# A change to a kernel

A Trainium2 kernel in raw Bass. Each change is traced through the code before it is run; then its result is given, and at the end why.

## The inputs

From the reference program:

~~~python
D_MODEL = 1024
BATCH = 1
SEQ = 1024
DEPTH = 2
ML_HEADS = 4
ML_DK = 64
ML_DV = 128
ML_CHUNK = 64
CONV_K = 4
GLA_HEADS = 4
GLA_DK = 64
GLA_DV = 128
GLA_CHUNK = 64
GLA_LOWRANK = 16
GLA_TAU = 16.0
ML_QK_W = ML_HEADS * ML_DK
ML_V_W = ML_HEADS * ML_DV
GLA_QK_W = GLA_HEADS * GLA_DK
GLA_V_W = GLA_HEADS * GLA_DV
AB_SPLITS = (2 * ML_QK_W, ML_V_W, ML_V_W, ML_HEADS, ML_HEADS, GLA_QK_W, GLA_QK_W, GLA_V_W, GLA_V_W, GLA_LOWRANK)
AB_IN = sum(AB_SPLITS)
AB_OUT = ML_V_W + GLA_V_W
SWA_Q_HEADS = 16
SWA_KV_HEADS = 2
SWA_HEAD_DIM = 64
SWA_GROUP = SWA_Q_HEADS // SWA_KV_HEADS
WINDOW = 128
ROT_DIM = SWA_HEAD_DIM // 4
ROPE_THETA = 500000.0
QKV_W = (SWA_Q_HEADS + 2 * SWA_KV_HEADS) * SWA_HEAD_DIM
N_GROUPS = 4
EXPERTS_PER_GROUP = 8
N_EXPERTS = N_GROUPS * EXPERTS_PER_GROUP
TOP_K = 2
D_FF_EXPERT = 512
MOE_BLOCK = 128
EPS = 1e-6
kernel_name = "hybrid_mlstm_gla_swa_hmoe"
F32 = jnp.float32
~~~

The reference program's inputs, by name, type and shape:

~~~text
x: float32 [1, 1024, 1024]
positions: int32 [1, 1024]
mix_norm: float32 [2, 1024]
ffn_norm: float32 [2, 1024]
final_norm: float32 [1024]
ab_w_in: float32 [1, 1024, 3096]
ab_conv_w: float32 [1, 4, 512]
ab_conv_b: float32 [1, 512]
ml_igate_b: float32 [1, 4]
ml_fgate_b: float32 [1, 4]
ml_head_norm: float32 [1, 512]
gla_w_lr_up: float32 [1, 16, 256]
gla_gate_b: float32 [1, 256]
gla_head_norm: float32 [1, 512]
ab_w_out: float32 [1, 1024, 1024]
swa_w_qkv: float32 [1, 1024, 1280]
swa_b_qkv: float32 [1, 1280]
swa_sinks: float32 [1, 16]
swa_w_o: float32 [1, 1024, 1024]
swa_b_o: float32 [1, 1024]
router_group_w: float32 [2, 1024, 4]
router_group_b: float32 [2, 4]
router_expert_w: float32 [2, 1024, 32]
router_expert_b: float32 [2, 32]
expert_w_gate: float32 [2, 32, 1024, 512]
expert_w_up: float32 [2, 32, 1024, 512]
expert_w_down: float32 [2, 32, 512, 1024]
~~~

## The kernel

This version passes the check below. Parts that the changes do not touch are left out, as marked.

~~~python
from contextlib import ExitStack
import concourse.bass as bass
from concourse import mybir
F32 = mybir.dt.float32
F32R = mybir.dt.float32r
I32 = mybir.dt.int32
U32 = mybir.dt.uint32
ALU = mybir.AluOpType
ACT = mybir.ActivationFunctionType
AX = mybir.AxisListType
ds = bass.ds
P = 128
BANK = 512
# ... lines 14 to 20 left out
Q_HEADS, KV_HEADS, HEAD_DIM, WINDOW = 16, 2, 64, 128
# ... lines 22 to 67 left out
        self.both, self.before = (exact[:, at:at + 128].rearrange("p (t e) -> p t e", t=4) for at in (768, 896))
# ... lines 69 to 91 left out
        last = v.tensor_scalar(R.before[:, 0], R.hot[:, 0, 0], 0.0, None, ALU.mult)
    else:
        last = v.tensor_tensor(R.before[:, t % 4], R.before[:, (t - 1) % 4].bitcast(F32), R.both[:, (t - 1) % 4].bitcast(F32), ALU.add)
# ... lines 95 to 111 left out
        last = v.scalar_tensor_tensor(R.block_hot[:, k], bc(c["iota"][:, 0:LEVELS], 2, N_EXPERTS), R.level[:, k:k + 1], bc(R.valued[:, k], 1, LEVELS), ALU.is_equal, ALU.mult)
# ... lines 113 to 120 left out
        last = mm(entered, R.slot_hot[:, k], R.block_hot[:, k].rearrange("p l n -> p (l n)"), start=(k == 0), stop=(k == 1))
# ... lines 122 to 153 left out
def experts(nc, keeper, c, A, layer, R, logits, weight, u_rows, y_rows, raw, raw_ready, over, after, ahead):
# ... lines 155 to 159 left out
    with ExitStack() as ctx:
# ... lines 161 to 171 left out
        (last_hi, last_lo), hot = split_tensor(mem, "last", [P, 1024]), mem.sb("hot", [P, 8, P], F32R)
# ... lines 173 to 254 left out
        def tensor(pe):
            pe.sem_inc(unit_done, SPLIT)
            pe.sem_inc(hid_turned_s, 1)
            def turn_x(e, j, pair):
                pe.wait_ge(gathered[j], 16 * pair + 16)
                for k in range(8):
                    last = nc.tensor.transpose(x_turned[:, k], x_rows[j][:, k * P:(k + 1) * P], c["ident"][:])
# ... lines 262 to 287 left out
            def turn_hid(e):
                pe.wait_ge(hid_ready, e + 2)
                for k in range(4):
                    last = nc.tensor.transpose(hid_turned[:, k], hid[:, k * P:(k + 1) * P], c["ident"][:])
# ... lines 292 to 300 left out
            for k in range(24):
                nc.tensor.transpose(x_turned[:, k % 4], c["ident"][:], c["ident"][:])
            pe.wait_ge(gathered[0], 16)
            for half in range(2):
                for k in range(4 * half, 4 * half + 4):
                    last = nc.tensor.transpose(x_turned[:, k], x_rows[0][:, k * P:(k + 1) * P], c["ident"][:])
# ... lines 307 to 328 left out
            for k in range(14):
                nc.tensor.transpose(x_turned[:, k % 4], c["ident"][:], c["ident"][:])
            down_of(E - 1, (last_pair, 6))
        def scalar(act):
            def make_hi(unit):
                act.wait_ge(raw_ready[raw_slot(unit)], loaded_count(unit))
                act.wait_ge(unit_done, number(unit) + 1)
                nc.scalar.activation(split[split_slot(unit)][0][:], raw[raw_slot(unit)][:], ACT.Copy).then_inc(hi_ready, 1)
            def x_high(e):
                act.wait_ge(x_turned_s, e + 1)
                nc.scalar.activation(x_hi[:], x_turned[:], ACT.Copy).then_inc(x_hi_s, 1)
# ... lines 340 to 343 left out
            def hid_high(e):
                act.wait_ge(hid_turned_s, e + 2)
                nc.scalar.activation(hid_hi[:], hid_turned[:], ACT.Copy).then_inc(hid_hi_s, 1)
            def copy_y(e, j, down_unit):
                act.wait_ge(unit_done, done_count(down_unit))
                act.wait_ge(y_free, e + 1)
                nc.scalar.activation(y[j][:], y_out[:], ACT.Copy).then_inc(y_copied, 1)
# ... lines 351 to 354 left out
            for half, (turned, done) in enumerate(((first_turned, first_hi), (x_turned_s, x_hi_s))):
                act.wait_ge(turned, 1)
                nc.scalar.activation(x_hi[:, 4 * half:4 * half + 4], x_turned[:, 4 * half:4 * half + 4], ACT.Copy).then_inc(done, 1)
# ... lines 358 to 387 left out
            for cols in row_halves:
                nc.scalar.activation(last_hi[:, cols], y_out[:, cols], ACT.Copy, scale=w_slot[:] if weighted else 1.0).then_inc(last_hi_made, 1)
# ... lines 390 to 392 left out
        def vector(dve):
# ... lines 394 to 441 left out
            if weighted:
                dve.drain()
                v.tensor_tensor(last_parts[:].rearrange("p (t n) -> p t n", t=8), bc(c["ident"][:], 1, 8), bc(w_last[:], 2, P), ALU.mult)\
# ... lines 445 to 486 left out
        def until_last_rows(engine, halves=2):
# ... lines 488 to 509 left out
def experts_over(nc, keeper, c, A, layer, R, u_rows, y_rows):
# ... lines 511 to 514 left out
    with ExitStack() as ctx:
# ... lines 516 to 527 left out
        def each_block(engine, body, first=None, last=None):
# ... lines 529 to 565 left out
        def tensor(pe):
            pe.sem_inc(s["y_made"], 1)
            def body(b, e):
                pe.wait_ge(s["gathered"], 16 * b + 16)
                for k in range(8):
                    last = nc.tensor.transpose(x_turned[:, k], x_rows[:, k * P:(k + 1) * P], c["ident"][:])
# ... lines 572 to 579 left out
                for k in range(4):
                    last = nc.tensor.transpose(hid_turned[:, k], hid[:, k * P:(k + 1) * P], c["ident"][:])
# ... lines 582 to 589 left out
        def scalar(act):
            def body(b, e):
# ... lines 592 to 595 left out
                nc.scalar.activation(y[:], y_out[:], ACT.Copy).then_inc(s["y_copied"], 1)
# ... lines 597 to 646 left out
def make_constants(nc, mem, A):
    c = {}
    for name, shape, dt in (
        ("ident", [P, P], F32), ("tri", [P, P], F32), ("tri_strict", [P, P], F32R), ("ones_exact", [P, P], F32R),
# ... lines 651 to 682 left out
def fill_patterns(nc, c, pool, router):
    for name, value in (("ident", 0.0), ("eps", EPS), ("ones_exact", 1.0), ("tri", 1.0), ("tri_gla", 1.0 / GLA_TAU),
# ... lines 685 to 691 left out
    for name, (pattern, step), op, fill in (
        ("ident", down, ALU.not_equal, 1.0), ("tri", up, ALU.is_ge, 0.0),
# ... lines 694 to 704 left out
    nc.gpsimd.tensor_tensor(c["tri_strict"][:], c["tri"][:], c["ident"][:], ALU.subtract)
# ... lines 706 to 712 left out
def layer0(nc, c, A, h, row_loads, const_loads, logits, router, gate_rows, u_rows, R, raw_ring, ring_ready, ahead):
    T, SLOTS, RAW, UNITS = 8, 3, 3, 9
    with ExitStack() as ctx:
# ... lines 716 to 772 left out
        bank = lambda n: pairs[n // 2][:, (n % 2) * BANK:(n % 2 + 1) * BANK]
# ... lines 774 to 791 left out
        names = ("rows_ready", "consts_ready", "filled", "by_channel_turned", "by_channel_made", "small_ready", "small_split", "rooted", "rows_made", "turned_u",
# ... lines 793 to 796 left out
                 "scored", "prob_made", "prob_turned", "prob_copied", "att_masked", "k_end_made", "k_turned", "k_rows_made", "k_end_copied",
                 "states_made", "s_odd_made", "s_even_made", "ml_made", "comb_made", "state_made", "gla_made", "gla_copied",
                 "ml_scaled", "shifts_made", "spread_done", "rstd_made", "rows_scaled", "rows_gated", "w_hi_made", "w_lo_made", "gain_ready", "router_ready",
                 "o_turned", "o_hi_made", "o_lo_made", "o_made", "h_made", "h_rooted", "r_rows_made", "r_turned", "r_cols_made", "r_done",
# ... lines 801 to 809 left out
        GATES, VALUES, N, GROUPS = 16, 32, 48, 24
# ... lines 811 to 814 left out
        with nc.Block() as block:
            @block.sync
            def _(sp):
# ... lines 818 to 867 left out
                for t in range(T):
# ... lines 869 to 877 left out
                    if t + 3 == T:
                        sp.wait_ge(s["gla_made"], T)
                        sp.wait_ge(s["prob_made"], T)
# ... lines 881 to 939 left out
            def _(pe):
                mm = nc.tensor.matmul
                pe.wait_ge(s["filled"], 1)
                def early_turns(n):
                    for k in range(n):
                        nc.tensor.transpose(bank(3)[:, (k % 4) * P:(k % 4 + 1) * P], c["ident"][:], c["ident"][:])
                def turn_x(t):
# ... lines 947 to 950 left out
                    for k in range(8):
                        last = nc.tensor.transpose(x_turned[t % 2][:, k], rows[t % 2][:, k * P:(k + 1) * P], c["ident"][:])
# ... lines 953 to 994 left out
                def turn_if():
                    pe.wait_ge(s["small_copied"], 4)
                    rows_ = slice(IF_HIGH, IF_LOW + 8)
                    for t in range(T):
                        last = nc.tensor.transpose(if_turned[:, t], small_cols[rows_, span(t)], c["ident"][rows_, rows_])
# ... lines 1000 to 1011 left out
                def spread_r(t):
# ... lines 1013 to 1015 left out
                    for head in range(4):
                        last = nc.tensor.transpose(bank(6 + t % 2)[:, span(head)], bc(r[:, t, head], 1, P), c["ident"][:])
# ... lines 1018 to 1034 left out
                def scores(t):
# ... lines 1036 to 1049 left out
                    last.then_inc(s["scored"], 1)
                def turn_keys(t):
# ... lines 1052 to 1056 left out
                    for a in range(2):
                        nc.tensor.transpose(C_[:, a * P:(a + 1) * P], qk[:, 2 + a, span(t)], c["ident"][:])
                    for a in range(2):
                        last = nc.tensor.transpose(C_[:, 256 + a * P:256 + (a + 1) * P], k_end[t % 2][:, a], c["ident"][:])
                    last.then_inc(s["k_turned"], 1)
                def turn_prob(t):
                    pe.wait_ge(s["prob_made"], t + 1)
                    pe.wait_ge(s["k_end_copied"], t + 1)
                    for j in range(4):
                        last = nc.tensor.transpose(C_[:, j * P:(j + 1) * P], prob[:, j * P:(j + 1) * P], c["ident"][:])
                    last.then_inc(s["prob_turned"], 1)
# ... lines 1068 to 1121 left out
                def turn_out(u, half):
# ... lines 1123 to 1138 left out
                    for k in range(4 * half, 4 * half + 4):
                        last = nc.tensor.transpose(out_bank(u, half)[:, (k % 4) * P:(k % 4 + 1) * P], h[:, u, k * P:(k + 1) * P], c["ident"][:])
# ... lines 1141 to 1161 left out
                def turn_rows(u, half):
# ... lines 1163 to 1172 left out
                    for k in range(4 * half, 4 * half + 4):
                        last = nc.tensor.transpose(row_bank(u, half)[:, (k % 4) * P:(k % 4 + 1) * P], h[:, u, k * P:(k + 1) * P], c["ident"][:])
# ... lines 1175 to 1249 left out
                def idle_turns(n):
                    for k in range(n):
                        nc.tensor.transpose(ODD[:, (k % 4) * P:(k % 4 + 1) * P], c["ident"][:], c["ident"][:])
# ... lines 1253 to 1291 left out
                nc.tensor.transpose(bank(0)[:, 0:60], channel_rows, c["ident"][0:60, 0:60]).then_inc(s["by_channel_turned"], 1)
# ... lines 1293 to 1332 left out
            def _(act):
# ... lines 1334 to 1342 left out
                def u_high(t):
                    act.wait_ge(s["turned_u"], t + 1)
                    a.activation(u_hi[:, t], x_turned[t % 2], ACT.Copy).then_inc(s["u_hi_made"], 1)
                def unit_high(i):
# ... lines 1347 to 1354 left out
                    a.activation(unit_hi[:, place(i)], raw[i % RAW][:], ACT.Copy, scale=c["mix_gain0"][:, i % 8:i % 8 + 1]).then_inc(s["unit_hi_made"], 1)
                def copy_small(half):
# ... lines 1357 to 1360 left out
                    for rows_ in (slice(0, LR_LOW + LOWRANK), slice(IF_HIGH, IF_LOW + 8)):
                        a.activation(small_cols[rows_, half * BANK:(half + 1) * BANK], x[rows_], ACT.Copy).then_inc(s["small_copied"], 1)
# ... lines 1363 to 1450 left out
                def copy_k_end(t):
# ... lines 1452 to 1454 left out
                    a.activation(k_end_rows[:], C_[:, 256:512], ACT.Copy).then_inc(s["k_end_copied"], 1)
                def copy_prob(t):
                    act.wait_ge(s["prob_turned"], t + 1)
                    if t >= 1:
                        act.wait_ge(s["ml_made"], t)
                    a.activation(prob_t[:], C_, ACT.Copy).then_inc(s["prob_copied"], 1)
                def w_high(k):
                    act.wait_ge(w_ready[k], 16)
                    a.activation(w_hi[:, k], w_raw[:, k], ACT.Copy, scale=c["y_gain"][:, k:k + 1]).then_inc(s["w_hi_made"], 1)
                def scale_ml(t):
                    act.wait_ge(s["comb_made"], t + 1)
                    for head in range(4):
                        x = value(t, 0, head * DV, (head + 1) * DV)
                        last = a.activation(x, x, ACT.Copy, scale=inv[:, t, head:head + 1], accum_out=mean[:, t, head:head + 1])
                    last.then_inc(s["ml_scaled"], 1)
                    act.drain()
                def copy_gla(t):
                    act.wait_ge(s["gla_made"], t + 1)
                    a.activation(value(t, 1, 0, BANK).rearrange("p (a o d) -> p o a d", a=2, o=2), gla_out, ACT.Copy).then_inc(s["gla_copied"], 1)
# ... lines 1474 to 1484 left out
                def scale_outputs(t):
                    act.wait_ge(s["rstd_made"], t + 1)
                    for mixer in range(2):
                        for head in range(4):
# ... lines 1489 to 1491 left out
                            else:
                                last = a.activation(x, x, ACT.Copy, scale=factor)
                    last.then_inc(s["rows_scaled"], 1)
                def out_high(u, half):
                    act.wait_ge(s["o_turned"], 2 * u + half + 1)
                    if half == (u >= MIXED) and u >= 1:
                        act.wait_ge(s["o_made"], 2 * u)
                    a.activation(o_hi[:, 4 * half:4 * half + 4], chunks(out_bank(u, half)), ACT.Copy).then_inc(s["o_hi_made"], 1)
# ... lines 1500 to 1504 left out
                def router_cols(u, half):
# ... lines 1506 to 1508 left out
                    a.activation(r_cols[:, 4 * half:4 * half + 4], chunks(row_bank(u, half)), ACT.Copy).then_inc(s["r_cols_made"], 1)
                def scale_last_rows():
# ... lines 1511 to 1513 left out
                    a.activation(rows_b, rows_b, ACT.Copy, scale=scale[:, T - 1:T]).then_inc(s["last_rows_scaled"], 1)
                copy_k_end(0)
                for t in range(T):
                    u, w = t - 2, t - 3
                    copy_prob(t)
                    if u >= 0:
                        out_high(u, 0)
                        out_high(u, 1)
# ... lines 1522 to 1545 left out
                out_high(T - 2, 0)
                out_high(T - 2, 1)
# ... lines 1548 to 1551 left out
                out_high(T - 1, 0)
                out_high(T - 1, 1)
# ... lines 1554 to 1560 left out
                for u in range(2):
                    act.wait_ge(ring_ready[u], 16)
                    a.activation(ahead.w_hi[u][:], raw_ring[u][:], ACT.Copy).then_inc(ahead.hi_ready, 1)
            @block.vector
            def _(dve):
# ... lines 1566 to 1738 left out
                def probabilities(t):
                    dve.wait_ge(s["scored"], t + 1)
                    dve.wait_ge(s["shift_made"], t + 1)
                    if t >= 1:
                        dve.wait_ge(s["prob_turned"], t)
# ... lines 1744 to 1746 left out
                    last.then_inc(s["prob_made"], 1)
# ... lines 1748 to 1797 left out
                def out_low(u, half):
                    part = slice(4 * half, 4 * half + 4)
                    dve.wait_ge(s["o_hi_made"], 2 * u + half + 1)
# ... lines 1801 to 1940 left out
def layer1(nc, keeper, before, c, A, h, weight, y_rows, logits, router, u_rows, R, raw_ring, ring_ready, S, ahead):
    n_q, n_kv, half = Q_HEADS * HEAD_DIM, KV_HEADS * HEAD_DIM, ROT // 2
    n_qk, n_heads = n_q + n_kv, Q_HEADS + KV_HEADS
    GROUPS, PER, T = 4, 4, 8
    LAST = GROUPS * T
    OUT = PER * HEAD_DIM
    W_O_HIGH_AT = {1: (0, 1), 2: (2, 3), 3: (4, 5), 4: (6, 7)}
    W_O_LOW_AT = {1: (0,), 2: (2,), 3: (4,), 4: (6,)}
    with ExitStack() as ctx:
# ... lines 1950 to 1952 left out
            first.sb("before", [P, 5 * 2048])
# ... lines 1954 to 1956 left out
            first.sb("before", [P, 4 * 2048])
# ... lines 1958 to 1985 left out
        cos, sin = (turning[:, (2 * n_heads + j * T) * half:(2 * n_heads + (j + 1) * T) * half].rearrange("p (t n) -> p t n", n=half) for j in range(2))
        half_sin, ang, turns = (mem.sb(x, [P, T, half]) for x in ("half_sin", "ang", "turns"))
        positions, pos = mem.sb("positions", [P, T], I32), mem.sb("pos", [P, T])
        root, scale, neg_sinks = mem.sb("root", [P, T]), mem.sb("scale", [P, T]), mem.sb("neg_sinks", [P, Q_HEADS])
        top, neg_top, total, sink_part = ([mem.sb(f"{x}{j}", [P, PER]) for j in range(3)] for x in ("top", "neg_top", "total", "sink_part"))
        newton = mem.sb("newton", [P, 1])
        inv = [mem.sb(f"inv{j}", [P, PER]) for j in range(3)]
        R.scratch(work[6][:], split_work[6][:], turning[:, 0:384])
        chunks = lambda x: x.rearrange("p (k n) -> p k n", k=8)
        heads4 = lambda x: x.rearrange("p (h b n) -> p h b n", h=PER, b=2)
        by_head = lambda x: x.rearrange("p (h n) -> p h n", h=PER)
        kv_high = [x.rearrange("p (k n) -> p k n", k=4) for x in (kv_first[:], split_work[1][:])]
        kv_hi, kv_lo = lambda k: kv_high[k // 4][:, k % 4], lambda k: kv_low[:, k]
        u_hi, u_lo = ([chunks(split_work[first + 2 * j][:]) for j in range(2)] for first in (3, 4))
        q_cols, prob_t = [chunks(work[j][:]) for j in range(2)], work[2][:]
        masked = [work[3][:, 0:BANK], work[3][:, BANK:], work[4][:, 0:BANK]]
        turned_at = lambda G: turned[:, PER * (G % 2):PER * (G % 2 + 1)]
        r_rows = [q[:, t + 2, 0:1024] for t in range(5)] + [raw_ring[4][:, 0:1024], late[:, 1], late[:, 2]]
        r_cols = chunks(bias_o)
        turned = mem.ps("turned", [P, 8, P])
        wide = [mem.ps(f"wide{j}", [P, 3 * BANK]) for j in range(2)]
        proj = [w[:, 0:2 * BANK] for w in wide]
        k_turn = [w[:, n_qk + n_kv:n_qk + n_kv + P] for w in wide]
        scores, out, product, Q_ = wide[0][:, 0:2 * BANK], wide[0][:, 2 * BANK:], wide[1][:, 0:2 * BANK], wide[1][:, 2 * BANK:]
        four = lambda x: x.rearrange("p (k n) -> p k n", k=4)
        row_bank = lambda u, half: Q_ if u < T - 2 else scores[:, half * BANK:(half + 1) * BANK]
        logits_at = lambda u: Q_[:, 0:ROUTED] if u < T - 2 else turned[:, 4 * (u - T + 2), 0:ROUTED]
        ranks_at = lambda t: Q_[:, 64:64 + N_EXPERTS] if t < T - 2 else out[:, 64:64 + N_EXPERTS] if t < T - 1 else turned[:, 0, 64:64 + N_EXPERTS]
        entered_at = lambda t: (out if t in (T - 3, T - 1) else Q_)[:, 128:128 + TABLE]
        counted = product[:, 0:N_EXPERTS]
# ... lines 2016 to 2022 stand in the diff
        w_ready, y_ready, stored = ([mem.sem(f"{n}{j}") for j in range(k)] for n, k in (("w_ready", 4), ("y_ready", 4), ("stored", 3)))
        w_in, w_o = A["swa_w_qkv"][0].rearrange("(k p) n -> p k n", p=P), A["swa_w_o"][0].rearrange("(k p) n -> p k n", p=P)
        import math
        import numpy as np
        part1 = 6.28125
        part2 = float(np.float32(math.floor((2 * math.pi - part1) * 2 ** 21) / 2 ** 21))
        part3 = 2 * math.pi - part1 - part2
        to_whole = 1.5 * 2.0 ** 23
        y = [[raw_ring[n][:, k * 1024:(k + 1) * 1024] for k in range(2)] for n in (4, 2, 3)]
        y.insert(1, [work[0][:], work[2][:]])
        y_slot = lambda t: 0 if t == 0 else 1 + (t - 1) % 3
        squares = lambda t: bias_o if t == 0 else y[y_slot(t)][0] if t < 4 else work[0][:]
        def w_high(act, u):
            act.wait_ge(w_ready[u], 16)
            before.until_last_unit(act, 4 + u // 2)
            for k in (2 * u, 2 * u + 1):
                last = nc.scalar.activation(w_hi[:, k], w_in_raw[u][:, k % 2], ACT.Copy, scale=c["mix_gain1"][:, k:k + 1])
            last.then_inc(s["w_hi_made"], 1)
        def w_low(dve, u):
            dve.wait_ge(s["w_hi_made"], u + 1)
            before.until_last_unit(dve, 6 + u // 2)
            for k in (2 * u, 2 * u + 1):
                last = nc.vector.scalar_tensor_tensor(w_lo[:, k], w_in_raw[u][:, k % 2], c["mix_gain1"][:, k:k + 1], w_hi[:, k].bitcast(F32), ALU.mult, ALU.subtract)
            last.then_inc(s["w_split"], 1)
        def sync_early(sp):
            sp.dma_start(positions[:], A["positions"][0].rearrange("(t p) -> p t", p=P), allow_slow_non_contiguous=True).then_inc(s["pos_ready"], 16)
        def until_first_tile(pool):
            pool.wait_ge(y_ready[0], 32)
        def scalar_early(act):
            a = nc.scalar
# ... lines 2053 to 2136 left out
        def gpsimd(pool):
# ... lines 2138 to 2140 left out
            def rotate(t):
# ... lines 2142 to 2154 left out
                pool.sem_inc(s["rotated"], 1)
# ... lines 2156 to 2204 left out
        def tensor(pe):
            def turn_first():
                for half, done, signal in ((0, "half_in", "half_turned"), (1, "combined", "u_turned")):
                    pe.wait_ge(s[done], 1)
                    for k in range(4 * half, 4 * half + 4):
                        last = nc.tensor.transpose(turned[:, k], h[:, 0, k * P:(k + 1) * P], c["ident"][:])
                    last.then_inc(s[signal], 1)
            def turn_u(t):
                pe.wait_ge(s["combined"], t + 1)
                pe.wait_ge(s["lo_made"], t)
                for k in range(8):
                    last = nc.tensor.transpose(turned[:, k], h[:, t, k * P:(k + 1) * P], c["ident"][:])
# ... lines 2217 to 2236 left out
            def project(t):
                j = t % 2
                if t >= 2:
                    pe.wait_ge(s["taken"], 2 * t - 2)
                    pe.wait_ge(s["keys_made"], t - 1)
# ... lines 2242 to 2253 left out
                if t >= 1:
                    turn_k(t - 1, k_turn[(t - 1) % 2])
# ... lines 2256 to 2261 left out
            def turn_first_queries():
                pe.wait_ge(s["lo_made"], T)
                for k in range(8):
                    last = nc.tensor.transpose(turned[:, k], q[:, 0, k * P:(k + 1) * P], c["ident"][:])
                last.then_inc(s["q_turned"], 1)
            def turn_k(t, dst):
                pe.wait_ge(s["rotated"], t + 1)
                if t >= 2:
                    pe.wait_ge(s["keys_made"], t - 1)
                nc.tensor.transpose(dst, q[:, t, n_q:n_qk], c["ident"][:]).then_inc(s["k_turned"], 1)
            def score(G):
                n, g = G // GROUPS, G % GROUPS
                if G == 0:
                    pe.wait_ge(s["taken"], 2 * (T - 1))
                else:
                    pe.wait_ge(s["masked_made"], G)
                if n == 0:
                    pe.wait_ge(s["q_copied"], 1)
                else:
                    pe.wait_ge(s["q_next"], G - GROUPS + 1)
                pe.wait_ge(s["keys_made"], n + 1)
                blocks = range(0 if n else 1, 2)
                for i in range(2):
                    for odd in range(2):
                        part = slice(HEAD_DIM * odd, HEAD_DIM * (odd + 1))
                        at = (2 * odd + i) * 2 * P
                        last = nc.tensor.matmul(scores[:, at + blocks[0] * P:at + 2 * P], q_cols[n % 2][part, 2 * g + i], keys[part, g // 2, n + blocks[0]:n + 2],
                                                start=True, stop=True)
                last.then_inc(s["scored"], 1)
            def turn(G):
                pe.wait_ge(s["normed"], G + 1)
                if G == 0:
                    pe.wait_ge(s["q_copied"], 1)
                if G > 1:
                    pe.wait_ge(s["own_made"], G - 1)
# ... lines 2297 to 2310 stand in the diff
                    else:
                        pe.wait_ge(s["own_made"], G + 1)
# ... lines 2313 to 2323 stand in the diff
                cols = slice(b * BANK, (b + 1) * BANK)
                for k in range(first, end):
                    if k % 2 == 0 and b == 0:
                        pe.wait_ge(s["o_lo_made"], GROUPS * u + k // 2 + 1)
                    if k == 0 and u >= 1:
                        pe.wait_ge(s["h_made"], 2 * u - 1 + b)
                    if u == 0 and b == 0:
                        if k == 0:
                            pe.wait_ge(s["taken"], 2 * T)
                        pe.wait_ge(s["w_split"], 5 + k // 2)
                        if k >= 1:
                            pe.wait_ge(s["odd_split"], (k + 1) // 2)
                    for n, (x, w) in enumerate(((hi, w_hi), (hi, w_lo), (lo, w_hi))):
                        last = nc.tensor.matmul(product[:, cols], x[:, k], w[:, k, cols], start=(k == 0 and n == 0), stop=(k == 7 and n == 2))
                    if k == 7:
                        last.then_inc(s["o_made"], 1)
            def turn_rows(u, half):
                pe.wait_ge(s["h_made"], 2 * u + half + 1)
                if u < T - 2:
                    if half == 1:
                        pe.wait_ge(s["r_cols_made"], 2 * u + 1)
                    elif u >= 1:
                        pe.wait_ge(s["logits_made"], u)
                    elif half == 0:
                        pe.wait_ge(s["keys_made"], T)
                elif u == T - 2:
                    pe.wait_ge(s["masked_made"], LAST)
                else:
                    pe.wait_ge(s["r_cols_made"], 2 * (T - 2) + half + 1)
                dst = row_bank(u, half)
                for k in range(4 * half, 4 * half + 4):
                    last = nc.tensor.transpose(dst[:, (k % 4) * P:(k % 4 + 1) * P], h[:, u, k * P:(k + 1) * P], c["ident"][:])
                last.then_inc(s["r_turned"], 1)
            def route_product(u, part=range(8)):
                if u == 0:
                    pe.wait_ge(s["router_scaled"], 1)
                if u == T - 2:
                    pe.wait_ge(s["own_made"], LAST)
# ... lines 2362 to 2370 left out
            def enter(t):
                pe.wait_ge(s["marked"], t + 1)
                if t == T - 3:
                    pe.wait_ge(s["o_lo_made"], LAST)
                    pe.wait_ge(s["q_next"], LAST - GROUPS)
# ... lines 2376 to 2379 left out
            def idle_turns(n):
                for k in range(n):
                    nc.tensor.transpose(product[:, BANK + (k % 4) * P:BANK + (k % 4 + 1) * P], c["ident"][:], c["ident"][:])
# ... lines 2383 to 2420 left out
                count()
                idle_turns(14)
                enter(b)
                idle_turns(18)
            spare = wide[1][:, 2 * BANK:]
            def early_turns(n):
                for k in range(n):
                    nc.tensor.transpose(spare[:, (k % 4) * P:(k % 4 + 1) * P], c["ident"][:], c["ident"][:])
            early_turns(10)
            last_rows(0)
            early_turns(20)
            turn_first()
            for t in range(T - 1):
                project(t)
            turn_first_queries()
            pe.wait_ge(s["taken"], 2 * (T - 1) - 2)
            pe.wait_ge(s["keys_made"], T - 2)
            make_kv(T - 1, "kv_last_made")
            score(0)
            project_last(0, 2)
            turn_k(T - 2, k_turn[0])
            score(1)
            project_last(2, 4)
            for n in range(T):
                for g in range(GROUPS):
                    G = GROUPS * n + g
                    if 1 < G < LAST - 2:
                        score(G + 2)
                    between(n, g, 0)
                    turn(G)
                    if n == 0:
# ... lines 2452 to 2461 stand in the diff
            def root_of(t):
                act.wait_ge(s["combined"], t + 1)
                if t >= 4:
                    act.wait_ge(s["combined"], T)
                a.activation(squares(t), h[:, t], ACT.Square, accum_out=c["sums"][:, t:t + 1])
                act.drain()
                a.activation(root[:, t:t + 1], c["sums"][:, t:t + 1], ACT.Sqrt, bias=c["eps"][:], scale=1.0 / 1024).then_inc(s["rooted"], 1)
            def u_high(t):
                act.wait_ge(s["u_turned"], t + 1)
                if t >= 2:
                    act.wait_ge(s["qkv_made"], t - 1)
                a.activation(u_hi[t % 2], turned[:], ACT.Copy).then_inc(s["hi_made"], 1)
            def w_o_high(k):
                act.wait_ge(w_ready[k // 2], 32)
                a.activation(w_hi[:, k], w_raw[:, k], ACT.Copy).then_inc(s["w_hi_made"], 1)
            def exponents(G):
                j = G % 3
                act.wait_ge(s["tops_made"], G + 1)
                for i in range(PER):
                    own = by_head(masked[j])[:, i]
                    a.activation(own, own, ACT.Exp, bias=neg_top[j][:, i:i + 1], scale=HEAD_DIM ** -0.5, accum_out=total[j][:, i:i + 1])
                a.activation(sink_part[j][:], sink_part[j][:], ACT.Exp).then_inc(s["prob_made"], 1)
            def norms(G):
                j = G % 3
                act.wait_ge(s["inv_made"], G + 1)
                for i in range(PER):
                    own = by_head(masked[j])[:, i]
                    last = a.activation(own, own, ACT.Copy, scale=inv[j][:, i:i + 1])
                last.then_inc(s["normed"], 1)
            def copy_own(G):
                act.wait_ge(s["scored"], G + 1)
                act.wait_ge(s["prob_turned"], G - 2)
                a.activation(by_head(masked[G % 3]), heads4(scores)[:, :, 1], ACT.Copy).then_inc(s["own_copied"], 1)
            def out_high(G):
                n, g = G // GROUPS, G % GROUPS
                act.wait_ge(s["out_ready"], G + 1)
                if n >= 2 and g == 0:
                    act.wait_ge(s["o_made"], 2 * (n - 1))
                a.activation(o_halves[n % 2][0][:, 2 * g:2 * g + 2], out[:, 0:2 * P].rearrange("p (k q) -> p k q", k=2), ACT.Copy).then_inc(s["o_hi_made"], 1)
            def next_queries(G):
# ... lines 2502 to 2507 stand in the diff
                a.activation(r_rows[u] if u + 1 < T else work[0][:], h[:, u], ACT.Square, accum_out=c["sums"][:, u:u + 1]).then_inc(s["h_squared"], 1)
            def router_cols(u, half):
                act.wait_ge(s["r_turned"], 2 * u + half + 1)
                if u == 0 and half == 0:
                    act.wait_ge(s["h_biased"], T)
                elif half == 0:
                    act.wait_ge(s["r_made"], u)
                a.activation(r_cols[:, 4 * half:4 * half + 4], four(row_bank(u, half)), ACT.Copy).then_inc(s["r_cols_made"], 1)
            def scale_last_rows():
                rows_b = chunks(r_rows[T - 1])[:, :, 0:64]
                act.wait_ge(s["last_gained"], 1)
                act.wait_ge(s["h_scaled"], T)
                a.activation(rows_b, rows_b, ACT.Copy, scale=scale[:, T - 1:T]).then_inc(s["last_rows_scaled"], 1)
            w_high(act, 2)
            for half, done, signal in ((0, "half_turned", "half_hi"), (1, "u_turned", "hi_made")):
                part = slice(4 * half, 4 * half + 4)
                act.wait_ge(s[done], 1)
                a.activation(u_hi[0][:, part], turned[:, part], ACT.Copy).then_inc(s[signal], 1)
            w_high(act, 3)
            act.wait_ge(s["kv_ready"], 16)
            for k in range(8):
                last = a.activation(kv_hi(k), w_kv[:, k], ACT.Copy, scale=c["mix_gain1"][:, k:k + 1])
            last.then_inc(s["kv_hi_made"], 1)
            root_of(0)
            for t in range(1, T):
                root_of(t)
                u_high(t)
            act.wait_ge(s["q_turned"], 1)
            a.activation(q_cols[0], turned[:], ACT.Copy).then_inc(s["q_copied"], 1)
            exponents(0)
            norms(0)
            exponents(1)
            for G in range(LAST):
                g, w = G % GROUPS, G // GROUPS - 2
                if 1 < G < LAST - 2:
                    copy_own(G + 2)
                if w >= 0 and g < 2:
                    router_cols(w, g)
                if G < LAST - 1:
# ... lines 2547 to 2555 stand in the diff
                    h_squares(w)
                if G in W_O_HIGH_AT:
                    w_o_high(W_O_HIGH_AT[G][1])
            for u in (T - 2, T - 1):
                router_cols(u, 0)
                h_squares(u)
                act.drain()
                a.activation(root[:, u:u + 1], c["sums"][:, u:u + 1], ACT.Sqrt, bias=c["eps"][:], scale=1.0 / 1024).then_inc(s["h_rooted"], 1)
                router_cols(u, 1)
            scale_last_rows()
            act.wait_ge(s["o_made"], 2 * T)
            for u in range(2):
                act.wait_ge(ring_ready[u], 16)
                a.activation(ahead.w_hi[u][:], raw_ring[u][:], ACT.Copy).then_inc(ahead.hi_ready, 1)
        def vector(dve):
            v = nc.vector
            def cosines():
                dve.wait_ge(s["sines"], 1)
                v.tensor_tensor(cos[:], half_sin[:], half_sin[:], ALU.mult)
                dve.drain()
                v.tensor_scalar(cos[:], cos[:], -2.0, 1.0, ALU.mult, ALU.add)
                dve.drain()
                dve.sem_inc(s["tables"], 1)
            def rows_in(t):
                j = y_slot(t)
                dve.wait_ge(y_ready[j], 32 * ((t - 1) // 3 + 1) if t else 32)
                v.scalar_tensor_tensor(h[:, t], y[j][0], weight[:, 0, t:t + 1], h[:, t], ALU.mult, ALU.add)
                dve.drain()
                v.scalar_tensor_tensor(h[:, t], y[j][1], weight[:, 1, t:t + 1], h[:, t], ALU.mult, ALU.add).then_inc(s["rows_in" if t == 0 else "combined"], 1)
            def last_in():
# ... lines 2586 to 2617 left out
            def store_keys(t, src):
# ... lines 2619 to 2622 left out
                last.then_inc(s["keys_made"], 1)
            def mask(G):
                g, j = G % GROUPS, G % 3
                if G < GROUPS:
                    dve.wait_ge(s["scored"], G + 1)
                    if G >= 3:
                        dve.wait_ge(s["prob_turned"], G - 2)
                    v.scalar_tensor_tensor(by_head(masked[j]), bc(c["tri_strict"][:].bitcast(F32), 1, PER), NEG, heads4(scores)[:, :, 1], ALU.mult, ALU.add)\
                        .then_inc(s["masked_made"], 1)
                else:
                    dve.wait_ge(s["own_copied"], G - GROUPS + 1)
                    v.copy_predicated(by_head(masked[j]), bc(c["tri_strict"][:].bitcast(U32), 1, PER), heads4(scores)[:, :, 0]).then_inc(s["masked_made"], 1)
                dve.drain()
                v.tensor_reduce(top[j][:], by_head(masked[j]), AX.X, ALU.max)
                dve.drain()
                ordered = lambda x: x[:, PER * g:PER * (g + 1)].rearrange("p (i o) -> p o i", o=2)
                pairs = lambda x: x[:].rearrange("p (o i) -> p o i", o=2)
                v.scalar_tensor_tensor(pairs(neg_top[j]), pairs(top[j]), -HEAD_DIM ** -0.5, ordered(neg_sinks), ALU.mult, ALU.min)
                dve.drain()
                v.tensor_tensor(pairs(sink_part[j]), ordered(c["sinks"]), pairs(neg_top[j]), ALU.add).then_inc(s["tops_made"], 1)
            def denominators(G):
                j = G % 3
                dve.wait_ge(s["prob_made"], G + 1)
                v.tensor_tensor(inv[j][:], total[j][:], sink_part[j][:], ALU.add)
                dve.drain()
                v.reciprocal(inv[j][:], inv[j][:]).then_inc(s["inv_made"], 1)
            def band_probs(G):
                dve.wait_ge(s["prob_turned"], G + 1)
                if G >= 1:
                    dve.wait_ge(s["out_ready"], G)
                for b in range(0 if G >= GROUPS else 1, 2):
                    v.tensor_tensor(by_head(prob_t[:, b * BANK:(b + 1) * BANK]), turned_at(G), bc(c["band"][:, b], 1, PER), ALU.mult).then_inc(s["own_made" if b else "prev_made"], 1)
# ... lines 2655 to 2664 stand in the diff
                dve.wait_ge(s["o_made"], 2 * u + b + 1)
                dve.wait_ge(s["h_biased"], u + 1)
                v.tensor_tensor(h[:, u, part], h[:, u, part], product[:, part], ALU.add).then_inc(s["h_made"], 1)
            def late_scale(u):
                dve.wait_ge(s["h_rooted"], u - T + 3)
                v.reciprocal(scale[:, u:u + 1], root[:, u:u + 1]).then_inc(s["h_scaled"], 1)
                dve.drain()
            by_chunk = lambda x: x.rearrange("p (q k) -> p k q", k=8)
            def normed_rows(u):
                if u == 0:
                    dve.wait_ge(s["gain_ready"], 16)
                in_rows = lambda x: x.rearrange("p (q k) -> p q k", k=8)
                dve.wait_ge(s["h_scaled"], u + 1)
                v.scalar_tensor_tensor(r_rows[u].rearrange("p (k q) -> p q k", k=8), in_rows(h[:, u]), scale[:, u:u + 1], in_rows(row_a[:, 0:1024]), ALU.mult, ALU.mult)\
                    .then_inc(s["r_rows_made"], 1)
            def gain_last_rows():
                v.tensor_tensor(chunks(r_rows[T - 1])[:, :, 0:64], by_chunk(h[:, T - 1])[:, :, 0:64], by_chunk(row_a[:, 0:1024])[:, :, 0:64], ALU.mult)\
                    .then_inc(s["last_gained"], 1)
            def norm_last_rows():
                v.scalar_tensor_tensor(chunks(r_rows[T - 1])[:, :, 64:P], by_chunk(h[:, T - 1])[:, :, 64:P], scale[:, T - 1:T], by_chunk(row_a[:, 0:1024])[:, :, 64:P],
                                       ALU.mult, ALU.mult).then_inc(s["r_rows_made"], 1)
            def take_logits(u, t_ranked, t_entered):
                dve.wait_ge(s["r_made"], u + 1)
                dve.wait_ge(s["h_scaled"], u + 1)
                if t_ranked >= 0:
                    dve.wait_ge(s["ranked"], t_ranked + 1)
                if t_entered >= 0:
                    dve.wait_ge(s["entered"], t_entered + 1)
                last = v.scalar_tensor_tensor(logits[:, u], logits_at(u), scale[:, u:u + 1], c["router_b"][:, 1], ALU.mult, ALU.add)
                if t_ranked >= 0:
                    last = take_ranks(v, R, t_ranked, ranks_at(t_ranked))
# ... lines 2696 to 2720 left out
            dve.wait_ge(s["kv_hi_made"], 1)
            for k in range(4):
                last = v.scalar_tensor_tensor(kv_lo(k), w_kv[:, k], c["mix_gain1"][:, k:k + 1], kv_hi(k).bitcast(F32), ALU.mult, ALU.subtract)
            last.then_inc(s["kv_lo_made"], 1)
            for t in range(T):
                if t >= 1:
                    take_qkv(t - 1)
                if t + 1 < T:
                    u_low(t + 1)
                if 2 * t + 2 < T:
                    rows_in(2 * t + 2)
                scale_of(t)
                if 1 <= t < T - 1:
                    store_keys(t - 1, k_turn[(t - 1) % 2])
                if 2 * t + 3 < T:
                    rows_in(2 * t + 3)
            mask(0)
            store_keys(T - 2, k_turn[0])
            mask(1)
            denominators(0)
            for G in range(LAST):
                n, g = G // GROUPS, G % GROUPS
                u, w = n - 1, n - 2
                if G == 0:
                    denominators(1)
                band_probs(G)
                if 0 < G < LAST - 1:
                    denominators(G + 1)
                if G == 3:
                    take_qkv(T - 1)
                if G < LAST - 2:
# ... lines 2752 to 2758 stand in the diff
                    if w >= 1:
                        choose_two(w - 1)
                if g == 1 and w >= 0:
                    normed_rows(w)
                if g == 2 and u >= 0:
                    residual(u, 0)
                    if w >= 0:
                        take_logits(w, w - 1, w - 2)
                    if 1 <= w < T - 3:
                        mark_slots(v, dve, c, R, w - 1)
                if g == 3 and w >= 0:
                    if 1 <= w < T - 3:
                        mark_hot(v, dve, c, R, w - 1, s["marked"])
                    choose_one(w)
                for k in W_O_LOW_AT.get(G, ()):
                    w_o_low(k)
            a, b = T - 2, T - 1
            choose_two(a - 1)
            residual(a, 1)
            out_low(LAST - 1)
            mark(a - 2)
            late_scale(a)
            normed_rows(a)
            dve.wait_ge(s["entered"], a - 1)
            ranks_of(a - 1)
            entries_of(a - 2)
            mark(a - 1)
            residual(b, 0)
            take_logits(a, -1, -1)
            choose_one(a)
            choose_two(a)
# ... lines 2790 to 2808 left out
    S.sync, S.gpsimd, S.tensor, S.scalar, S.vector, S.sync_early, S.scalar_early, S.vector_early = sync, gpsimd, tensor, scalar, vector, sync_early, scalar_early, vector_early
    S.until_first_tile = until_first_tile
def finish(nc, keeper, before, c, A, h, weight, y_rows, out, S):
    T, ACC, both = 8, 4, (2, 4, 6)
    with ExitStack() as ctx:
# ... lines 2814 to 2839 left out
        def tensor(pe):
            mm = nc.tensor.matmul
            def rows(t):
                if t == 0:
                    for k in range(14):
                        at = BANK + (k % 4) * P
                        nc.tensor.transpose(acc[3][:, at:at + P], c["ident"][:], c["ident"][:])
# ... lines 2847 to 2861 left out
        def scalar_early(act):
            before.until_last_unit(act, 5)
            for t in range(T):
                for k in (0, 1) if t in both else (1,):
                    last = nc.scalar.activation(diag[:, t, k], c["ident"][:], ACT.Copy, scale=weight[:, k, t:t + 1])
# ... lines 2867 to 2877 left out
        def vector(dve):
# ... lines 2879 to 2886 left out
            def normed(t):
# ... lines 2888 to 2896 left out
            for t in range(T):
# ... lines 2898 to 2901 left out
                normed(t)
    S.sync, S.gpsimd, S.tensor, S.scalar, S.vector, S.sync_early, S.scalar_early, S.vector_early = sync, gpsimd, tensor, scalar, vector, sync_early, scalar_early, vector_early
# ... lines 2904 to 2947 left out
~~~

## The check

Each version is built for the chip and then run in the instruction-level simulator with its race detector on. The run must end, and the outputs must be finite and agree with the reference within bounds. A version can fail by a data race, a semaphore race, a deadlock, NaN or inf, wrong values, a read of memory that it has not written, or a refusal by the build. The simulator fills memory that was never written with NaN and refuses most reads of bytes that still belong to an earlier tile.

## Change 1, to the kernel above

~~~diff
--- before.py
+++ after.py
@@ -2016,7 +2016,7 @@
         names = ("pos_ready", "bias_ready", "bias_o_ready", "kv_ready", "router_ready", "gain_ready", "reduced", "sines", "tables",
                  "rows_in", "last_in", "half_in", "half_turned", "half_hi", "half_lo", "combined", "rooted", "u_turned", "hi_made", "lo_made", "kv_hi_made", "kv_lo_made", "w_hi_made", "w_split", "odd_split",
                  "qkv_made", "kv_last_made", "w_used", "taken", "rotated", "h_biased", "k_turned", "keys_made", "q_turned", "q_copied",
-                 "scored", "own_copied", "masked_made", "tops_made", "prob_made", "inv_made", "normed", "prob_turned", "prev_made", "own_made", "out_ready", "q_next",
+                 "queries_turned", "scored", "own_copied", "masked_made", "tops_made", "prob_made", "inv_made", "normed", "prob_turned", "prev_made", "own_made", "out_ready", "q_next",
                  "o_hi_made", "o_lo_made", "o_made", "h_made", "h_squared", "h_rooted", "h_scaled", "r_rows_made", "r_turned", "r_cols_made",
                  "r_made", "router_scaled", "last_gained", "last_rows_scaled", "logits_made", "chosen", "ranked", "marked", "entered", "counted")
         s = {n: mem.sem(n) for n in names}
@@ -2297,14 +2297,21 @@
                 for i in range(PER):
                     last = nc.tensor.transpose(turned_at(G)[:, i], by_head(masked[G % 3])[:, i], c["ident"][:])
                 last.then_inc(s["prob_turned"], 1)
+                n, g = G // GROUPS, G % GROUPS
+                if n < T - 1:
+                    if G == 0:
+                        pe.wait_ge(s["keys_made"], T - 1)
+                    else:
+                        pe.wait_ge(s["q_next"], G)
+                    pe.wait_ge(s["rotated"], n + 2)
+                    for i in range(2):
+                        last = nc.tensor.transpose(out[:, OUT + i * P:OUT + (i + 1) * P], q[:, n + 1, (2 * g + i) * P:(2 * g + i + 1) * P],
+                                                   c["ident"][:])
+                    last.then_inc(s["queries_turned"], 1)
             def weigh(G):
                 n, g = G // GROUPS, G % GROUPS
-                if G == 0:
-                    pe.wait_ge(s["keys_made"], T - 1)
-                else:
+                if G > 0:
                     pe.wait_ge(s["o_lo_made"], G)
-                    if G <= LAST - GROUPS:
-                        pe.wait_ge(s["q_next"], G)
                 for b in range(0 if n else 1, 2):
                     if b == 0:
                         pe.wait_ge(s["prev_made"], G - GROUPS + 1)
@@ -2313,11 +2320,6 @@
                     for odd in range(2):
                         last = nc.tensor.matmul(out[HEAD_DIM * odd:HEAD_DIM * (odd + 1), 0:2 * P], vals[:, n + b - 1, (g // 2) * HEAD_DIM:(g // 2 + 1) * HEAD_DIM],
                                                 prob_t[:, (PER * b + 2 * odd) * P:(PER * b + 2 * odd + 2) * P], start=(b == 0 or n == 0), stop=(b == 1))
-                if n < T - 1:
-                    pe.wait_ge(s["rotated"], n + 2)
-                    for i in range(2):
-                        last = nc.tensor.transpose(out[:, OUT + i * P:OUT + (i + 1) * P], q[:, n + 1, (2 * g + i) * P:(2 * g + i + 1) * P],
-                                                   c["ident"][:])
                 last.then_inc(s["out_ready"], 1)
             def project_out(u, b, first, end):
                 hi, lo = o_halves[u % 2]
@@ -2452,10 +2454,10 @@
                         if G < 2:
                             score(G + 2)
                         project_last(4 + G, 5 + G)
+                    if G == 6:
+                        turn_k(T - 1, k_turn[1])
                     between(n, g, 1)
                     weigh(G)
-                    if G == 5:
-                        turn_k(T - 1, k_turn[1])
             after_attention()
         def scalar(act):
             a = nc.scalar
@@ -2502,6 +2504,7 @@
                 n, g = G // GROUPS, G % GROUPS
                 if G == 0:
                     act.wait_ge(s["kv_last_made"], 1)
+                act.wait_ge(s["queries_turned"], G + 1)
                 a.activation(q_cols[(n + 1) % 2][:, 2 * g:2 * g + 2], out[:, OUT:BANK].rearrange("p (k q) -> p k q", k=2), ACT.Copy).then_inc(s["q_next"], 1)
             def h_squares(u):
                 act.wait_ge(s["h_made"], 2 * u + 2)
@@ -2547,9 +2550,9 @@
                     norms(G + 1)
                 if G in W_O_HIGH_AT:
                     w_o_high(W_O_HIGH_AT[G][0])
-                out_high(G)
                 if G < LAST - GROUPS:
                     next_queries(G)
+                out_high(G)
                 if G < LAST - 2:
                     exponents(G + 2)
                 if w >= 0 and g == 0:
@@ -2655,10 +2658,7 @@
             def out_low(G):
                 n, g = G // GROUPS, G % GROUPS
                 hi, lo = o_halves[n % 2]
-                if n < T - 1:
-                    dve.wait_ge(s["q_next"], G + 1)
-                else:
-                    dve.wait_ge(s["o_hi_made"], G + 1)
+                dve.wait_ge(s["o_hi_made"], G + 1)
                 v.tensor_tensor(lo[:, 2 * g:2 * g + 2], out[:, 0:2 * P].rearrange("p (k q) -> p k q", k=2), hi[:, 2 * g:2 * g + 2].bitcast(F32), ALU.subtract).then_inc(s["o_lo_made"], 1)
             def residual(u, b):
                 part = slice(b * BANK, (b + 1) * BANK)
@@ -2752,7 +2752,7 @@
                     mask(G + 2)
                 if G < LAST - 1:
                     out_low(G)
-                if G == 5:
+                if G == 6:
                     store_keys(T - 1, k_turn[1])
                 if g == 0 and w >= 0:
                     residual(w, 1)
~~~

### Trace

1. Hunks in order.
   - Names: adds semaphore "queries_turned".
   - `turn(G)`: gains, for n < 7, waits on `keys_made`/`q_next`/`rotated`, two transposes into `out[:, 256:512]`, and an increment of `queries_turned`.
   - `weigh(G)`: loses the `keys_made` and `q_next` waits, and the transposes; `o_lo_made` stays for G > 0.
   - `turn_k(T - 1, k_turn[1])`: moves from after `weigh(5)` to G == 6, before `between` and `weigh`.
   - `next_queries`: gains a wait on `queries_turned` at G + 1.
   - ACT loop: `next_queries(G)` now precedes `out_high(G)`.
   - `out_low`: waits on `o_hi_made` at G + 1 for every n.
   - DVE loop: `store_keys(T - 1, ...)` moves from G == 5 to G == 6.

2. Geometry. `wide[j]` is 3 * 512 fp32, three banks of 2 KiB. `out = wide[0][:, 2 * BANK:]` is exactly one bank. `OUT = PER * HEAD_DIM` = 256, so `weigh` writes columns 0 to 255 and the query transposes write 256 to 511 of that same bank. `n_qk + n_kv` = 1152 + 128 = 1280, so `k_turn[0]` is `out[:, 256:384]` and `k_turn[1]` is `Q_[:, 256:384]`. The new operands are the same kind as before: SBUF `q`, the identity, a PSUM output, two 128-column transposes. They are legal.

3. Is the first query transpose safe against the last key turn, which uses `out[:, 256:384]`? `turn(0)` runs `pe.wait_ge(s["keys_made"], T - 1)`, so 7 stores are complete, the seventh being `store_keys(T - 2, k_turn[0])`, reached after `mask(0)`. PE has issued `score(0)` and `turn_k(T - 2, ...)` before, so DVE can arrive there. `weigh(0)` comes later in PE order and inherits the wait.

4. Can the new semaphore cycle? For G = 0: `turn(0)` raises `queries_turned` to 1; ACT `next_queries(0)` wants 1 and raises `q_next` to 1; `turn(1)` wants `q_next` 1. For G = 13: `turn(13)` needs `q_next` 13, from `next_queries(12)`, which needs `queries_turned` 13, from `turn(12)`. Last: G = 27 (n = 6) needs `q_next` 27 and `rotated` 8; G = 28 has n = 7 and skips the block, and ACT stops on `G < LAST - GROUPS`, also 28. Both sides count 28.
   `score(G + 2)` needs `q_next` at G - 1, which `next_queries(G - 2)` supplies. `norms(G)` is in ACT trip G - 1, before `next_queries(G - 1)`, so `normed` closes no loop either. Among the printed waits no cycle appears.

5. Does `next_queries` overwrite live `q_cols`? It writes `q_cols[(n + 1) % 2]`, last read by scores of tile n - 1. Those matmuls precede `turn(G)` on PE, and the Trainium skill's TensorE page says matmuls start and complete in program order; the `queries_turned` increment rides on the later transpose. The overwrite is ordered.

6. Moved key turn. At G = 6, PE does `turn_k` before `weigh(6)`; DVE does `store_keys` after `out_low(6)`, which needs `o_hi_made` 7 and hence `weigh(6)`. `residual(0, 0)` follows in that DVE trip, so `turn_rows(0, 0)`, which waits for `keys_made` T and needs `h_made`, cannot be demanded before it by the printed lines. The body of `between` is left out.

7. Does ACT/DVE reading of `out` stay ordered within one G? ACT queues `next_queries(G)` before `out_high(G)`, and `out_low(G)` waits for `o_hi_made` G + 1. ACT is strict FIFO, and its increment fires at completion, so `out_low(G)` follows both ACT reads of that G.

8. Removed waits. Previously the PE write of columns 256 to 511 sat behind `pe.wait_ge(s["o_lo_made"], G)`, so all reads of group G - 1 were over. Now the transposes of `turn(G)` have only `q_next` G and `rotated` n + 2, plus `normed` G + 1 and `own_made` G - 1 above them. What is ACT doing then? Take G = 1. ACT trip 0 runs `norms(1)`, `next_queries(0)` (`q_next` = 1), then `out_high(0)` reading `out[:, 0:2 * P]` once `out_ready` is 1. `normed` 2 was given before that read. So after `weigh(0)` PE may write `out[:, 256:512]` for `turn(1)` while ACT runs `out_high(0)` and then DVE runs `out_low(0)`. The bytes are disjoint, but bank and quadrants are the same.

9. Could another PE wait before `turn(1)` order it? `score(3)` stands after `turn(1)` in trip 1. In later trips `score(G + 2)` wants `masked_made` G + 2, given by `mask(G + 1)`, which DVE issues in trip G - 1 before `out_low(G - 1)`. That does not cover the read. `between` is left out, but it would have to order PE behind `out_low(G - 1)` in every trip; the printed `o_lo_made` wait in `project_out` concerns an earlier tile's u, and `weigh(G)`, holding the matching wait, comes after the transposes.

10. The second side: `next_queries(G)` against `weigh(G)`. For G = 0, ACT starts once `queries_turned` is 1 and reads `out[:, 256:512]`. PE goes on to `weigh(0)`, whose printed waits are only on the probabilities: `band_probs(0)` needs `prob_turned` 1, given by the same `turn(0)`. No wait makes `weigh(0)` follow `next_queries(0)`; formerly `out_ready` was raised by the last transpose, after the matmuls. So PE writes columns 0 to 255 while ACT reads 256 to 511 of that bank, with no semaphore between. This involves no call to `between` for its ordering on ACT's side.

11. Is same-bank access with disjoint columns a conflict? The Trainium skill's PSUM page says two engines in one bank and quadrant at once raise a collision even at disjoint columns, and that PSUM must be guarded by bank and quadrant. Both accesses span partitions 0 to 127, so no quadrant separates them. The check counts a PSUM bank conflict as a data race.

12. Values otherwise: the `start` matmuls clear written-bits over the bank, not data, and the query transposes neither accumulate nor fall between the two `b` steps of `weigh`. Arithmetic is unchanged if timing is kind.

13. Weighing. Semaphore counts, buffer reuse and deadlock close. Two places leave PE writes and ACT or DVE reads of the single `out` bank unordered; the first met is `next_queries(0)` against `weigh(0)`, then `turn(1)` against `out_high(0)` and `out_low(0)`. The missing order holds on any schedule of the printed waits. A race detector that follows banks should report it; only one that compares bytes alone would let it through. The forecast is a data race on the `out` bank.

Verdict before the run: it fails with a data race (chance of passing: 17 in 100).

### Result

The version failed with a data race.

~~~text
PsumBankConflict: PSUM bank conflict (core 0): PE WRITE(l1_wide0) and the earlier Activation READ(l1_wide0) both use PSUM bank 4, partitions 0-31, and nothing orders them: the earlier instruction is Activation instruction #798 and engine PE is only synchronized with Activation instructions through #793.
Prior Instruction I-9193 : ACT Activation wait:S[l1_queries_turned]>=1 out=[dt.float32@l1_work4_set:[[1024, 128], [1, 256]]] in=[dt.float32@l1_wide0_set+1280:[[1536, 128], [1, 256]], 0, 1, 0] func=ActivationFunctionType.Copy  update:S[l1_q_next]++1
Current Instruction I-7404 :  PE Matmult wait:S[l1_own_made]>=1 out=[dt.float32@l1_wide0_set+1024:[[1536, 64], [1, 256]]] in=[dt.float32@l1_work0_set+512:[[1024, 128], [1, 256]], dt.float32@l1_vals_set:[[1024, 128], [1, 64]]] start_tensor_calc=True stop_tensor_calc=True tile_size=(128, 64) tile_position=(0, 0) 
~~~

## Trying a fix

Step 10 found this fault. Activation #798 is `next_queries(0)`, reading `l1_wide0` from 1280; the matmul writes 1024 in `weigh(0)`, while PE is synchronized only through #793. `weigh` must wait for `q_next`. Step 8's second gap needs `o_lo_made` before the query transposes.

~~~diff
--- before.py
+++ after.py
@@ -2304,4 +2304,5 @@
                     else:
                         pe.wait_ge(s["q_next"], G)
+                        pe.wait_ge(s["o_lo_made"], G)
                     pe.wait_ge(s["rotated"], n + 2)
                     for i in range(2):
@@ -2311,4 +2312,6 @@
             def weigh(G):
                 n, g = G // GROUPS, G % GROUPS
+                if n < T - 1:
+                    pe.wait_ge(s["q_next"], G + 1)
                 if G > 0:
                     pe.wait_ge(s["o_lo_made"], G)
@@ -2545,4 +2548,6 @@
                 if 1 < G < LAST - 2:
                     copy_own(G + 2)
+                if G < LAST - GROUPS:
+                    next_queries(G)
                 if w >= 0 and g < 2:
                     router_cols(w, g)
@@ -2551,6 +2556,4 @@
                 if G in W_O_HIGH_AT:
                     w_o_high(W_O_HIGH_AT[G][0])
-                if G < LAST - GROUPS:
-                    next_queries(G)
                 out_high(G)
                 if G < LAST - 2:
~~~

Every use of the `out` bank now alternates: query transposes, `next_queries(G)`, `weigh(G)`, `out_high(G)`, `out_low(G)`, next transposes. `next_queries` moves ahead of `router_cols` and `norms`, so that the new wait in `weigh` does not stand behind the `router_cols` of the same ACT trip. Both counts reach 28 and the printed waits form no cycle. A deadlock through the left-out body of `between`, or a second conflict in a bank touched by the moved key turn, remains possible; passing is likelier. Chance of passing: 77 in 100.

The patched version passed the check.

The pass confirms that the patched order holds in the simulator; the patched version was not run on a chip. The patch cures the fault, giving up the overlap of `weigh(G)` with `next_queries(G)`, and of the query transposes with the previous group's `out_low`. No run tested the `o_lo_made` hunk or the move of `next_queries` alone; the move guarded against left-out lines. "Every use" is too wide: `k_turn[0]` and `enter` also use `out`.

## Why change 1 failed

The deciding rule is in the Trainium skill's PSUM page: two engines in one bank and quadrant at once collide, with wrong reads on trn2 for disjoint columns too. Before change 1 the query transposes followed the matmuls in `weigh`, `out_ready` rose after both, and `pe.wait_ge(s["o_lo_made"], G)` guarded the next group. A chip is exposed whenever the two accesses overlap; change 1 was not run on one.

The trace in hindsight. The forecast was right, and step 10, with the bank rule of step 11, decided it.

Step 10 passed over `score(2)`, `project_last(4, 5)` and `between(0, 0, 1)`, which stand on PE between `turn(0)` and `weigh(0)`. The bodies of the last two are not fully printed, so its "No wait makes `weigh(0)` follow `next_queries(0)`" rested partly on left-out lines until the message settled it. Step 9 likewise rested on the unseen `between`.

The second gap, `turn(1)` against `out_high(0)` and `out_low(0)`, was reported by no run. The patched version closes it with the `o_lo_made` wait before the query transposes.

To carry over. When PSUM writes and their reader's signal move earlier within a loop, list every PE write to the same bank and quadrant that now follows that signal, and check that it is ordered after that reader or that the reader is ordered after it, even where the columns are disjoint. Check also that the moved writes still wait for the bank's previous readers.
